# A change to a kernel

A Trainium2 kernel in raw Bass. Each change is traced through the code before it is run; then its result is given, and at the end why.

## The inputs

From the reference program:

~~~python
D_MODEL = 1024
BATCH = 1
SEQ = 256
DEPTH = 2
D_PLE = 256
HEAD_DIM = 64
FOX_WIDTH = D_MODEL // 2
FOX_HEADS = FOX_WIDTH // HEAD_DIM
HGRN_WIDTH = D_MODEL // 2
HGRN_HEADS = HGRN_WIDTH // HEAD_DIM
HGRN_KEY_DIM = HEAD_DIM
HGRN_VAL_DIM = HEAD_DIM
D_MIX = FOX_WIDTH + HGRN_WIDTH
IN_SPLIT_SIZES = (FOX_WIDTH, FOX_WIDTH, FOX_WIDTH, FOX_HEADS, HGRN_WIDTH, HGRN_WIDTH, HGRN_WIDTH, HGRN_WIDTH)
D_IN = sum(IN_SPLIT_SIZES)
IN_SPLIT_IDX = tuple(int(v) for v in np.cumsum(IN_SPLIT_SIZES)[:-1])
Q_BLOCK = 128
CHUNK = 64
D_FF = 2816
N_EXPERTS = 8
TOP_K = 2
D_EXPERT = 3584
N_DENSE = (DEPTH + 1) // 2
N_MOE = DEPTH // 2
EPS = 1e-6
kernel_name = "hybrid_fox_hgrn2_moe_ple_trunk"
_drawn_inputs = setup_inputs
def setup_inputs(seed: int = 0) -> dict:
    key = jax.random.key(seed)
    ks = jax.random.split(key, 21)
    def nrm(k, shape, scale):
        return jax.random.normal(k, shape, jnp.float32) * scale
    def gain(k, shape):
        return 1.0 + nrm(k, shape, 0.02)
    return {
        'x': nrm(ks[0], (BATCH, SEQ, D_MODEL), 1.0),
        'p': nrm(ks[1], (DEPTH, BATCH, SEQ, D_PLE), 1.0),
        'w_in': nrm(ks[2], (DEPTH, D_MODEL, D_IN), D_MODEL ** -0.5),
        'fox_gate_bias': 2.0 + nrm(ks[3], (DEPTH, FOX_HEADS), 0.5),
        'fox_out_gain': gain(ks[4], (DEPTH, FOX_WIDTH)),
        'hgrn_lb_logits': nrm(ks[5], (DEPTH, HGRN_WIDTH), 0.1),
        'hgrn_out_gain': gain(ks[6], (DEPTH, HGRN_WIDTH)),
        'w_out': nrm(ks[7], (DEPTH, D_MIX, D_MODEL), D_MIX ** -0.5),
        'mix_norm_gain': gain(ks[8], (DEPTH, D_MODEL)),
        'ffn_norm_gain': gain(ks[9], (DEPTH, D_MODEL)),
        'ple_norm_gain': gain(ks[10], (DEPTH, D_MODEL)),
        'w_ffn_gate': nrm(ks[11], (N_DENSE, D_MODEL, D_FF), D_MODEL ** -0.5),
        'w_ffn_up': nrm(ks[12], (N_DENSE, D_MODEL, D_FF), D_MODEL ** -0.5),
        'w_ffn_down': nrm(ks[13], (N_DENSE, D_FF, D_MODEL), D_FF ** -0.5),
        'w_router': nrm(ks[14], (N_MOE, D_MODEL, N_EXPERTS), D_MODEL ** -0.5),
        'w_exp_gate': nrm(ks[15], (N_MOE, N_EXPERTS, D_MODEL, D_EXPERT), D_MODEL ** -0.5),
        'w_exp_up': nrm(ks[16], (N_MOE, N_EXPERTS, D_MODEL, D_EXPERT), D_MODEL ** -0.5),
        'w_exp_down': nrm(ks[17], (N_MOE, N_EXPERTS, D_EXPERT, D_MODEL), D_EXPERT ** -0.5),
        'w_ple': nrm(ks[18], (DEPTH, D_PLE, D_MODEL), D_PLE ** -0.5),
        'w_ple_gate': nrm(ks[19], (DEPTH, D_MODEL, D_MODEL), D_MODEL ** -0.5),
        'final_norm_gain': gain(ks[20], (D_MODEL,)),
    }
def setup_inputs(seed=0):
    import zlib
    import numpy as np
    out = dict(_drawn_inputs(seed))
    spreads = {}
    factors = {'hgrn_out_gain': 4.846,
     'ple_norm_gain': 40.115,
     'final_norm_gain': 25.621,
     'ffn_norm_gain': 2.877,
     'fox_out_gain': 2.723}
    for name, (base, spread) in spreads.items():
        noise = np.random.default_rng([zlib.crc32(name.encode()), seed]).standard_normal(out[name].shape)
        drawn = base * np.exp(spread * noise) if base else spread * noise
        out[name] = __import__('jax').numpy.asarray(drawn.astype(out[name].dtype))
    for name, factor in factors.items():
        out[name] = (out[name] * factor).astype(out[name].dtype)
    return out
~~~

## The kernel

This version passes the check below. Parts that the changes do not touch are left out, as marked.

~~~python
from contextlib import ExitStack
import concourse.bass as bass
from concourse import mybir
P = 128
DEPTH = 2
SEQ = 256
TT = SEQ // P
D = 1024
KT = D // P
DPLE = 256
PKT = DPLE // P
HD = 64
NH = 8
# ... lines 14 to 17 left out
NE = 8
DEX = 3584
NC = 512
HALF = KT // 2
CHUNK = HALF * NC
RAW = 7
SPLIT = 3
FFR = (DFF + NC - 1) // NC
EXR = DEX // NC
OVER = (2 * SEQ) // (P + 1)
ITEMS = NE + OVER
# ... lines 29 to 40 left out
COL = dict(fq=0, fk=W, fv=2 * W, fg=3 * W, hq=3 * W + NH, hf=4 * W + NH, hi=5 * W + NH, hg=6 * W + NH)
IN_ORDER = ["hf", "hq", "fq", "fk", "fv", "hi", "hg"]
IN_TRANSPOSED = IN_ORDER[0:4]
ROW_NORM = lambda k: (k % 3) * DEPTH * KT + (k // 3) * KT
# ... lines 45 to 47 left out
EXP_ORDER = [("g", 0, 0), ("g", 0, 1), ("u", 0, 0), ("u", 0, 1)]
# ... lines 49 to 51 left out
EXP_LOADS = len(EXP_ORDER)
LO_DVE = 1408
# ... lines 54 to 72 left out
STATIC = static_chunks()
NSTATIC = len(STATIC)
TAIL = ple_chunks(1)
# ... lines 76 to 79 left out
def trunk(nc, x, p, w_in, fox_gate_bias, fox_out_gain, hgrn_lb_logits, hgrn_out_gain, w_out,
# ... lines 81 to 83 left out
    with ctx:
        def sb(name, shape, dt=F32):
            return ctx.enter_context(nc.sbuf_tensor(name, shape, dt))
        def sem(name):
            return ctx.enter_context(nc.semaphore(name))
        def sems(name, n):
            return [sem(f"{name}{i}") for i in range(n)]
        raw = sb("raw", [P, RAW, CHUNK])
        whi = sb("whi", [P, SPLIT, CHUNK], F32R)
        wlo = sb("wlo", [P, SPLIT, CHUNK], F32R)
        h = sb("h", [P, TT, D])
        un = sb("un", [P, TT, D])
# ... lines 96 to 100 left out
        vec = sb("vec", [P, P])
        rows = sb("rows", [P, P])
        ident = sb("ident", [P, P])
        masks = sb("masks", [P, NL, P])
        causal = sb("causal", [P, P])
        before = sb("before", [P, P])
# ... lines 107 to 153 left out
        uTe = region(0, KT, P)
        exs = [region(1024 + 512 * i, NC) for i in range(2)]
        exh = [region(2048 + 512 * i, NC) for i in range(2)]
        uTeh, uTel = uTh[:, :, 0:P], uTl[:, :, 0:P]
        exhT = [hTr[:, i, 0:NC].rearrange("p (c n) -> p c n", c=4) for i in range(2)]
        ye = region(4096, D)
        sel = region(5120, TT, P)
        selg = region(5376, TT, P)
        combT = region(5632, TT, P)
# ... lines 163 to 165 left out
        def bank(b, *shape):
            if len(shape) == 2:
                return psum[b][:, 0:shape[0] * shape[1]].rearrange("p (a b) -> p a b", a=shape[0])
            return psum[b][:, :]
# ... lines 170 to 180 left out
        topi = small[:, at[0]:at[0] + 2 * NE].bitcast(U32)
        at[0] += 2 * NE
        oh1, oh2, selected = stat(2 * NE), stat(2 * NE), stat(2 * NE)
        gdiff, gexp, g1, g2 = stat(TT), stat(TT), stat(TT), stat(TT)
        table = stat(5 * NE).rearrange("p (a b) -> p a b", a=5)
        tprod = stat(5 * NE).rearrange("p (a b) -> p a b", a=5)
        items = stat(5 * (ITEMS + 1)).rearrange("p (a b) -> p a b", a=5)
        over, nover, hot = stat(NE), stat(NE), stat(NE)
# ... lines 189 to 199 stand in the diff
        small_in = sem("small_in")
        wfg_in = sems("wfg_in", DEPTH)
        p_in = sems("p_in", DEPTH)
        fgain_in = sem("fgain_in")
        stored = sem("stored")
        consts = sem("consts")
        zeroed = sem("zeroed")
        vec_T = sem("vec_T")
        vec_ready = sem("vec_ready")
        dchain = sem("dchain")
        achain = sem("achain")
        NN = 3 * DEPTH + 1
        sq_done = sem("sq_done")
        ms_ready = sem("ms_ready")
        ry_ready = sem("ry_ready")
        un_ready = sem("un_ready")
        uT_psum = sem("uT_psum")
        tmp_ready = sem("tmp_ready")
        uh_ready = sem("uh_ready")
        uT_ready = sem("uT_ready")
        h_ready = {k: sem(f"h_ready{k}") for k in (1, 2, 3, 4, 6)}
        lb_max, lb_exp, lb_ready = sem("lb_max"), sem("lb_exp"), sem("lb_ready")
        fgp = sems("fgp", DEPTH)
        proj_a = sems("proj_a", DEPTH)
        proj_d = sems("proj_d", DEPTH)
        fg_abs, fg_exp, fg_ln, negc_ready = (sems(n, DEPTH) for n in ("fg_abs", "fg_exp", "fg_ln", "negc_ready"))
        en_ready, f_ready, logf_ready = (sems(n, DEPTH) for n in ("en_ready", "f_ready", "logf_ready"))
        arg_ready = sems("arg_ready", DEPTH)
        exp_ready = sems("exp_ready", DEPTH)
        xl_ready = sems("xl_ready", DEPTH)
        lev = sems("lev", DEPTH)
        lev_d = sems("lev_d", DEPTH)
        logits = sems("logits", DEPTH)
        nmax_ready = sems("nmax_ready", DEPTH)
        probs_ready = sems("probs_ready", DEPTH)
        pT_psum = sems("pT_psum", DEPTH)
        pT_ready = sems("pT_ready", DEPTH)
        hgrn_o = sems("hgrn_o", DEPTH)
        hgrn_c = sems("hgrn_c", DEPTH)
# ... lines 239 to 245 left out
        sel_ready, gath, etmp_ready, euh_ready, uTe_ready, comb_ps, comb_ready = (sem(n) for n in (
            "sel_ready", "gath", "etmp_ready", "euh_ready", "uTe_ready", "comb_ps", "comb_ready"))
        exsil, exh_ready, exT_ps, exT_hi, exT_ready = (sem(n) for n in ("exsil", "exh_ready", "exT_ps", "exT_hi", "exT_ready"))
        y_a, y_d, comb, hacc, mchain = (sem(n) for n in ("y_a", "y_d", "comb", "hacc", "mchain"))
# ... lines 250 to 252 left out
        def source(key):
            kind, l, c, hf = key
# ... lines 255 to 270 left out
        def as_k(v, k):
            return v.rearrange("p (k n) -> p k n", k=k)
        def fills(n):
            return n // RAW + 1
        def exp_filled(n, i):
            return filled[(NSTATIC + n) % RAW], i * (16 * EXP_LOADS // RAW) + 16 * fills(NSTATIC + n)
        def lo_part(engine, n, c0=0, c1=CHUNK):
            return engine.tensor_tensor(wlo[:, n % SPLIT, c0:c1], raw[:, n % RAW, c0:c1],
                                        whi[:, n % SPLIT, c0:c1].bitcast(F32), ALU.subtract)
        block = ctx.enter_context(nc.Block())
        @block.sync
        def _(sp):
            sp.dma_start(h[:, :, :], x[0].rearrange("(t p) d -> p t d", p=P)).then_inc(x_in, 16)
            sp.wait_ge(zeroed, 3)
            for k, g in enumerate((mix_norm_gain, ffn_norm_gain, ple_norm_gain)):
                r0 = k * DEPTH * KT
                sp.dma_start(rows[r0:r0 + DEPTH * KT, :], g.rearrange("l (k p) -> (l k) p", p=P)).then_inc(vec_in, 16)
            for l in range(DEPTH):
                r0 = ROW_OUT + l * KT
                sp.dma_start(rows[r0:r0 + NP, :], fox_out_gain[l].rearrange("(k p) -> k p", p=P)).then_inc(vec_in, 16)
                sp.dma_start(rows[r0 + NP:r0 + KT, :], hgrn_out_gain[l].rearrange("(k p) -> k p", p=P)).then_inc(vec_in, 16)
                sp.dma_start(rows[ROW_LB + l * NP:ROW_LB + (l + 1) * NP, :],
                             hgrn_lb_logits[l].rearrange("(k p) -> k p", p=P)).then_inc(vec_in, 16)
            for n, key in enumerate(STATIC):
                src = source(key)
                if n >= RAW:
                    sp.wait_ge(consumed, n - RAW + 1)
                sp.dma_start(as_k(raw[:, n % RAW, :], src.shape[1]), src).then_inc(filled[n % RAW], 16)
            sp.wait_ge(table_ready, 1)
            n_items = sp.value_load(item_expert[0:1, ITEMS:ITEMS + 1], min_val=NE, max_val=ITEMS)
            with sp.Fori(0, n_items) as i:
                e = sp.value_load(item_expert[0:1, bass.ds(i, 1)], min_val=0, max_val=NE - 1)
                for n, (kind, r, hf) in enumerate(EXP_ORDER):
                    sp.wait_ge(consumed, i * EXP_LOADS + (NSTATIC + n - RAW + 1))
                    if kind == "d":
                        r0 = r * NC + hf * 2 * P
                        src = w_exp_down[0, bass.ds(e, 1), r0:r0 + 2 * P, :]
                    else:
                        w = w_exp_gate if kind == "g" else w_exp_up
                        src = w[0, bass.ds(e, 1), hf * HALF * P:(hf + 1) * HALF * P, r * NC:(r + 1) * NC]
                    s = (NSTATIC + n) % RAW
                    sp.dma_start(as_k(raw[:, s, :], 2 if kind == "d" else HALF),
                                 src.rearrange("a (k p) n -> p (a k) n", p=P)).then_inc(filled[s], 16)
# ... lines 314 to 320 stand in the diff
            sp.wait_ge(stored, 16 * TT)
        @block.gpsimd
        def _(pool):
            nz = 0
            for t in (rows, wfg, bias, ident, masks, before, pick):
                v = t[:, :, :] if len(t.shape) == 3 else t[:, :]
                nc.gpsimd.memset(v, 0.0).then_inc(zeroed, 1)
                nz += 1
# ... lines 329 to 336 left out
            nc.gpsimd.affine_select(out=ident[:, :], in_=ident[:, :], compare_op=ALU.not_equal, fill=1.0,
# ... lines 338 to 361 left out
            for n in range(NSTATIC):
                pool.wait_ge(hi_a, n + 1)
                lo_part(nc.gpsimd, n).then_inc(lo_s, 1)
            pool.wait_ge(table_ready, 1)
            n_items = pool.value_load(item_expert[0:1, ITEMS:ITEMS + 1], min_val=NE, max_val=ITEMS)
            with pool.Fori(0, n_items) as i:
                for n in range(EXP_LOADS):
                    pool.wait_ge(hi_a, i * EXP_LOADS + (NSTATIC + n + 1))
# ... lines 370 to 376 stand in the diff
            def link(ins):
                chain[0] += 1
                ins.then_inc(achain, 1)
                act.wait_ge(achain, chain[0])
            act.wait_ge(zeroed, 3)
            def load_wfg(l):
                src = rows_of(w_in[l], 0, KT, COL["fg"], NH)
                for c0 in (0, HD):
                    act.dma_start(wfg[:, :, c0:c0 + NH], src).then_inc(wfg_in[l], 16)
# ... lines 386 to 405 left out
            def hi_upto(m):
                while ahead[0] <= min(m, NSTATIC - 1):
                    n = ahead[0]
                    act.wait_ge(filled[n % RAW], 16 * fills(n))
                    if n >= SPLIT:
                        act.wait_ge(consumed, n - SPLIT + 1)
                    nc.scalar.activation(whi[:, n % SPLIT, :], raw[:, n % RAW, :], ACT.Copy).then_inc(hi_a, 1)
# ... lines 413 to 419 left out
            def mixer(l):
# ... lines 421 to 436 left out
                for j, (to, name, c) in enumerate(dest):
                    u = 5 + j
                    end = done(("in", l, name, c if name in IN_TRANSPOSED else 1))
# ... lines 440 to 450 left out
                for u, unit in enumerate(UNITS):
# ... lines 452 to 460 left out
                    if u == 0:
                        for tt in range(TT):
                            act.wait_ge(hgrn_o[l], tt + 1)
                            nc.scalar.activation(un[:, tt, W:2 * W], bank(2 + tt), ACT.Copy).then_inc(hgrn_c[l], 1)
# ... lines 465 to 467 left out
                for half in range(2):
# ... lines 469 to 474 left out
                    nc.scalar.activation(sq, un[:, :, c0:c0 + W], ACT.Square).then_inc(hsq[l], 1)
                    inv_root(hm, hln, hy, hry[l], (hms[l], half + 1))
                hi_parts(TURN_MIX[l])
            def pT_out(l, u):
                act.wait_ge(pT_psum[l], u + 1)
                if u >= 2:
                    act.wait_ge(fox_o[l], u - 1)
                nc.scalar.activation(probsT[u % 2], bank(SBANK[u], 4, P), ACT.Copy).then_inc(pT_ready[l], 1)
            def ple(l, ready, gate_in, c):
                hi_upto(c + 2)
                act.wait_ge(pT_ps[l], 1)
                nc.scalar.activation(pT[0], bank(0, PKT, SEQ), ACT.Copy).then_inc(pT_hi[l], 1)
                norm(3 * l + 2, ready, c + 1)
                for jj, j in enumerate(GORDER):
# ... lines 489 to 495 stand in the diff
            nc.scalar.activation(lbb, lba, ACT.Exp).then_inc(lb_exp, 1)
            norm(0, lambda t: act.wait_ge(x_in, 16), -1)
            mixer(0)
            norm(1, lambda t: act.wait_ge(h_ready[1], 2 * TT), STATIC.index(("out", 0, 1, 1)))
            load_wfg(1)
            load_p(0)
            def silu(r):
                n = ff_halves(r) * NC // 2
                end = done(("fg", 0, r, ff_halves(r) - 1))
                hi_upto(end + 1)
                for t in range(TT):
                    act.wait_ge(consumed, end)
# ... lines 508 to 510 left out
            def hidden_hi(r):
                nt = 2 * ff_halves(r)
                hi_upto(done(("fg", 0, r + 1, 0) if r + 1 < FFR else ("fu", 0, r, ff_halves(r) - 1)) + 1)
                for t in range(TT):
                    act.wait_ge(ffT_ps, 2 * r + t + 1)
                    nc.scalar.activation(ffT[0][:, t, 0:nt, :], bank(2 + t, 4, P)[:, 0:nt, :], ACT.Copy).then_inc(ffT_hi, 1)
# ... lines 517 to 525 left out
            def gate_in(n):
                end = done(("pg", 0, n, 1))
                hi_upto(end + 1)
                act.wait_ge(consumed, end)
            ple(0, lambda t: act.wait_ge(h_ready[2], 2 * TT), gate_in, STATIC.index(("pe", 0, 0, 0)) - 1)
            norm(3, lambda t: act.wait_ge(h_ready[3], 2 * TT), STATIC.index(("pg", 0, 1, 1)))
            mixer(1)
            norm(4, lambda t: act.wait_ge(h_ready[4], 2 * TT), NSTATIC - 1)
            load_p(1)
            act.wait_ge(rdiff, 1)
# ... lines 536 to 582 stand in the diff
        def _(dve):
            V = nc.vector
            chain = [0]
            def link(ins):
                chain[0] += 1
                ins.then_inc(dchain, 1)
                dve.wait_ge(dchain, chain[0])
            def refine(v, y, t):
                link(V.tensor_tensor(t, y, y, ALU.mult))
                link(V.tensor_tensor(t, t, v, ALU.mult))
                link(V.tensor_scalar(t, t, -0.5, 1.5, ALU.mult, ALU.add))
                link(V.tensor_tensor(y, y, t, ALU.mult))
            def norm_stats(k):
                dve.wait_ge(sq_done, k * TT + TT)
                V.tensor_scalar(ms, ssq, 1.0 / D, EPS, ALU.mult, ALU.add).then_inc(ms_ready, 1)
# ... lines 598 to 600 left out
            def norm(k):
                norm_stats(k)
                for t in range(TT):
                    V.tensor_scalar(un[:, t, :], h[:, t, :], ry[:, t:t + 1], None, ALU.mult).then_inc(un_ready, 1)
                gains(TURN_NORM[k], ROW_NORM(k))
            def gains(turn, row):
                for j in range(2 * TT):
                    t, q = j // 2, j % 2
                    dve.wait_ge(uT_psum, 4 * turn + j + 1)
                    g = vec[:, row + 4 * q:row + 4 * q + 4].unsqueeze(2).to_broadcast([P, 4, P])
                    V.tensor_tensor(uT[:, 4 * q:4 * q + 4, t * P:(t + 1) * P], bank(4 + j, 4, P), g,
                                    ALU.mult).then_inc(tmp_ready, 1)
                for j in range(2 * TT):
                    s = (slice(None), slice(4 * (j % 2), 4 * (j % 2) + 4), slice(j // 2 * P, (j // 2 + 1) * P))
                    dve.wait_ge(uh_ready, 4 * turn + j + 1)
                    V.tensor_tensor(uTl[s], uT[s], uTh[s].bitcast(F32), ALU.subtract).then_inc(uT_ready, 1)
            def add_out(l, ready):
                for j, (t, n) in enumerate([(0, 0), (1, 0), (0, 1), (1, 1)]):
                    dve.wait_ge(consumed, done(("out", l, n, 1)))
                    hv_ = h[:, t, n * NC:(n + 1) * NC]
                    V.tensor_tensor(hv_, bank(j), hv_, ALU.add).then_inc(ready, 1)
# ... lines 622 to 624 left out
            def mixer(l):
# ... lines 626 to 704 left out
                def head_norm(half):
                    c0 = W if half == 0 else 0
                    v = un[:, :, c0:c0 + W]
                    if half == 1:
                        dve.wait_ge(probs_ready[l], 2 * NH)
                        link(V.reciprocal(rinv, rsum))
                        for t in range(TT):
                            dve.wait_ge(fox_o[l], 2 if t == 0 else len(UNITS))
                            r = rinv[:, t * NH:(t + 1) * NH].unsqueeze(2).to_broadcast([P, NH, HD])
                            V.tensor_tensor(un[:, t, 0:W].rearrange("p (h d) -> p h d", h=NH), bank(2 + t, NH, HD), r,
                                            ALU.mult).then_inc(fox_n[l], 1)
                    dve.wait_ge(hsq[l], half + 1)
                    link(V.tensor_reduce(hm, sq.rearrange("p t (h d) -> p (t h) d", d=HD), AX, ALU.add))
                    V.tensor_scalar(hm, hm, 1.0 / HD, EPS, ALU.mult, ALU.add).then_inc(hms[l], 1)
# ... lines 719 to 721 left out
                    for t in range(TT):
                        vt = v[:, t, :].rearrange("p (h d) -> p h d", h=NH)
                        y = hy[:, t * NH:(t + 1) * NH].unsqueeze(2).to_broadcast([P, NH, HD])
                        if half == 0:
                            link(V.tensor_tensor(vt, vt, y, ALU.mult))
                            V.tensor_tensor(v[:, t, :], v[:, t, :], hgate[:, t, :], ALU.mult).then_inc(mix_ready[l], 1)
                        else:
                            if t == 0:
                                dve.wait_ge(fox_n[l], TT)
                            V.tensor_tensor(vt, vt, y, ALU.mult).then_inc(mix_ready[l], 1)
                dve.wait_ge(proj_a[l], 12)
                head_norm(0)
# ... lines 734 to 743 stand in the diff
                    s = slice(n * NC, (n + 1) * NC)
                    link(V.tensor_tensor(prod[:, t, s], bank(j), sig[:, t, s], ALU.mult))
                    V.tensor_tensor(h[:, t, s], h[:, t, s], prod[:, t, s], ALU.add).then_inc(h_ready[3 * l + 3], 1)
            dve.wait_ge(vec_T, 1)
            V.tensor_copy(vec[:, :], bank(0)[:, 0:P]).then_inc(vec_ready, 1)
            dve.wait_ge(vec_ready, 1)
            l0, l1 = (vec[:, ROW_LB + l * NP:ROW_LB + (l + 1) * NP] for l in range(2))
            link(V.tensor_tensor(lbc, l0, l1, ALU.max))
# ... lines 752 to 755 left out
            link(V.tensor_tensor(lbc, lbb[:, 0:NP], lbb[:, NP:2 * NP], ALU.add))
            link(V.reciprocal(lbc, lbc))
            link(V.memset(lb[:, 0, :], 0.0))
            link(V.tensor_tensor(lb[:, 1, :], lbb[:, NP:2 * NP], lbc, ALU.mult))
            link(V.tensor_scalar(oml[:, :, :], lb[:, :, :], -1.0, 1.0, ALU.mult, ALU.add))
# ... lines 761 to 764 left out
            def hidden(r):
                n = ff_halves(r) * NC // 2
                for t in range(TT):
                    dve.wait_ge(ffsil, 2 * r + t + 1)
                    dve.wait_ge(consumed, done(("fu", 0, r, ff_halves(r) - 1)))
                    V.tensor_tensor(ffh[t][:, 0:n], bank(2 + t)[:, 0:n], ffs[t][:, 0:n], ALU.mult).then_inc(ffh_ready, 1)
# ... lines 771 to 779 left out
            for j in range(4):
                t, n = j // 2, j % 2
                dve.wait_ge(consumed, done(("fd", 0, FFR - 1, ff_halves(FFR - 1) - 1)))
                hv_ = h[:, t, n * NC:(n + 1) * NC]
                V.tensor_tensor(hv_, bank(4 + j), hv_, ALU.add).then_inc(h_ready[2], 1)
# ... lines 785 to 797 left out
            for t in range(TT):
                c = slice(t * NE, (t + 1) * NE)
                link(V.tensor_scalar(oh1[:, c], iota[:, 0:NE], topf[:, t * NE:t * NE + 1], None, ALU.is_equal))
                link(V.tensor_scalar(oh2[:, c], iota[:, 0:NE], topf[:, t * NE + 1:t * NE + 2], None, ALU.is_equal))
            V.tensor_tensor(selected, oh1, oh2, ALU.add).then_inc(sel_count, 1)
            dve.wait_ge(rexp, 1)
            link(V.tensor_scalar(g1, gexp, 1.0, None, ALU.add))
            link(V.reciprocal(g1, g1))
            link(V.tensor_tensor(g2, gexp, g1, ALU.mult))
            for t in range(TT):
                c = slice(t * NE, (t + 1) * NE)
                link(V.tensor_scalar(oh1[:, c], oh1[:, c], g1[:, t:t + 1], None, ALU.mult))
                link(V.scalar_tensor_tensor(table[:, 2 + t, :], oh2[:, c], g2[:, t:t + 1], oh1[:, c], ALU.mult, ALU.add))
            link(V.tensor_copy(table[:, 4, :], iota[:, 0:NE]))
            dve.wait_ge(ranks, 1)
            dve.wait_ge(sel_count, 1)
            for t in range(TT):
                c = slice(t * NE, (t + 1) * NE)
                link(V.scalar_tensor_tensor(table[:, t, :], bank(1)[:, c], 1.0, selected[:, c], ALU.add, ALU.mult))
# ... lines 817 to 822 stand in the diff
                link(V.tensor_tensor(hot, hot, over, ALU.mult))
                link(V.tensor_tensor(tprod, table, hot.unsqueeze(1).to_broadcast([P, 5, NE]), ALU.mult))
                link(V.tensor_reduce(items[:, :, NE + n], tprod, AX, ALU.add))
            link(V.tensor_scalar(items[:, 0:2, NE:ITEMS], items[:, 0:2, NE:ITEMS], -float(P), None, ALU.add))
            V.tensor_scalar(items[:, 4, ITEMS:ITEMS + 1], nover[:, NE - 1:NE], float(NE), None, ALU.add).then_inc(hacc, 1)
            dve.wait_ge(hacc, 1)
# ... lines 829 to 877 stand in the diff
                link(V.tensor_scalar(fout[:, t, :], h[:, t, :], ry[:, t:t + 1], None, ALU.mult))
                V.tensor_tensor(fout[:, t, :], fout[:, t, :], fgain, ALU.mult).then_inc(out_ready, 1)
        @block.tensor
        def _(pe):
            T = nc.tensor
            def norm(k):
                for t in range(TT):
                    pe.wait_ge(un_ready, k * TT + t + 1)
                    transposes(t)
            def transposes(t):
                for q in range(2):
                    for c in range(4):
                        last = T.transpose(bank(4 + 2 * t + q, 4, P)[:, c, :], un[:, t, (4 * q + c) * P:(4 * q + c + 1) * P], ident[:, :])
                    last.then_inc(uT_psum, 1)
            def product(o, sth, stl, mvh, mvl, start, stop):
                T.matmul(o, sth, mvh, start=start, stop=False)
                T.matmul(o, sth, mvl, start=False, stop=False)
                return T.matmul(o, stl, mvh, start=False, stop=stop)
# ... lines 896 to 901 left out
            def both_tiles(banks, w, hf, nk):
                wh, wl = w
                for t in range(TT):
                    s = slice(t * P, (t + 1) * P)
                    for k in range(nk):
                        kk = hf * HALF + k
                        last = product(banks[t], uTh[:, kk, s], uTl[:, kk, s], wh[:, k, :], wl[:, k, :],
                                       start=kk == 0, stop=kk == KT - 1)
                last.then_inc(consumed, 1)
            def mixer(l):
# ... lines 912 to 926 left out
                def transposed(name, c):
                    o = bank(begin(), 2, SEQ)
                    wh, wl = arrived(("in", l, name, c))
                    for m in range(2):
                        s = slice(m * P, (m + 1) * P)
                        for k in range(KT):
                            last = product(o[:, m, :], wh[:, k, s], wl[:, k, s], uTh[:, k, :], uTl[:, k, :],
                                           start=k == 0, stop=k == KT - 1)
                    last.then_inc(consumed, 1)
                def level(i):
# ... lines 937 to 944 left out
                    for t in range(TT if i < NL else 1):
                        for par in range(2):
# ... lines 947 to 949 left out
                            for m in range(NP):
                                last = T.matmul(b[:, m, :], left[r, m, ts_ * P:(ts_ + 1) * P],
# ... lines 952 to 958 left out
                for k in range(KT):
                    last = T.matmul(bank(b)[:, 0:SEQ], wfg[:, k, :], uT[:, k, :], start=k == 0, stop=k == KT - 1)
# ... lines 961 to 976 left out
                for u, (t, par, heads) in enumerate(UNITS):
# ... lines 978 to 983 left out
                    for i, hd in enumerate(heads):
                        o = bank(SBANK[u])[:, i * n:(i + 1) * n]
                        T.matmul(o, qT[r, hd // 2, t * P:(t + 1) * P], kT[r, hd // 2, 0:n], start=True, stop=False)
                        last = T.matmul(o, pick[r, hd, :], negc[r, 0:n], start=False, stop=True)
                    last.then_inc(logits[l], 1)
                for t in range(TT):
                    for hd in range(NH):
# ... lines 991 to 993 left out
                        last = T.matmul(o, scores[:, t, hd, :], hv[:, t, hd * HD:(hd + 1) * HD], start=t == 0, stop=True)
                    last.then_inc(hgrn_o[l], 1)
                def attend(u):
# ... lines 997 to 1001 left out
                    for i, hd in enumerate(heads):
                        for kt in range(nk):
                            last = T.matmul(bank(2 + t)[:, hd * HD:(hd + 1) * HD], probsT[u % 2][:, i * nk + kt, :],
# ... lines 1005 to 1007 left out
                for u, (t, par, heads) in enumerate(UNITS):
                    ph += len(heads)
                    pe.wait_ge(probs_ready[l], ph)
                    for c in range(4):
                        last = T.transpose(bank(SBANK[u], 4, P)[:, c, :], probs[u % 2][:, c * P:(c + 1) * P], ident[:, :])
# ... lines 1013 to 1023 left out
            def ple(l, chunk_in):
                pe.wait_ge(p_in[l], 16)
                for t in range(TT):
                    for k in range(PKT):
                        last = T.transpose(bank(0, PKT, SEQ)[:, k, t * P:(t + 1) * P], pn[:, t, k * P:(k + 1) * P], ident[:, :])
                last.then_inc(pT_ps[l], 1)
                wh, wl = chunk_in(0)
                pe.wait_ge(pT_rd[l], 1)
                for j in range(4):
                    s, c = slice(j // 2 * P, (j // 2 + 1) * P), slice(j % 2 * NC, (j % 2 + 1) * NC)
                    for k in range(PKT):
                        last = product(bank(j), pT[0][:, k, s], pT[1][:, k, s], wh[:, k, c], wl[:, k, c],
                                       start=k == 0, stop=k == PKT - 1)
                last.then_inc(consumed, 1)
                norm(3 * l + 2)
                pe.wait_ge(uT_ready, 4 * TURN_NORM[3 * l + 2] + 4)
                for n in range(2):
                    for hf in range(2):
                        both_tiles([bank(4 + 2 * t + n) for t in range(TT)], chunk_in(1 + 2 * n + hf), hf, HALF)
# ... lines 1043 to 1055 left out
            def turn_hidden(r):
                for t in range(TT):
                    pe.wait_ge(ffh_ready, 2 * r + t + 1)
                    for c in range(2 * ff_halves(r)):
                        last = T.transpose(bank(2 + t, 4, P)[:, c, :], ffh[t][:, c * P:(c + 1) * P], ident[:, :])
                    last.then_inc(ffT_ps, 1)
            def down(r):
                pe.wait_ge(ffT_ready, 2 * r + 2)
                for hf in range(ff_halves(r)):
                    wh, wl = arrived(("fd", 0, r, hf))
                    for c in range(2):
                        cc = 2 * hf + c
                        end = r == FFR - 1 and cc == 2 * ff_halves(r) - 1
                        for j in range(4):
                            t, s = j // 2, slice(j % 2 * NC, (j % 2 + 1) * NC)
                            last = product(bank(4 + j), ffT[0][:, t, cc, :], ffT[1][:, t, cc, :], wh[:, c, s], wl[:, c, s],
                                           start=r == 0 and cc == 0, stop=end)
                    last.then_inc(consumed, 1)
# ... lines 1074 to 1088 left out
            ple(0, lambda k: arrived(PLE0[k]))
# ... lines 1090 to 1095 left out
            for t in range(TT):
                for k in range(KT):
                    last = T.matmul(bank(0)[:, t * NE:(t + 1) * NE], uT[:, k, t * P:(t + 1) * P], wr[:, k, :], start=k == 0, stop=k == KT - 1)
            last.then_inc(rlog, 1)
            pe.wait_ge(sel_count, 1)
            s0, s1 = selected[:, 0:NE], selected[:, NE:2 * NE]
            one = ones[:, 0:P]
            T.matmul(bank(1)[:, 0:NE], before[:, :], s0, start=True, stop=True)
            T.matmul(bank(1)[:, NE:2 * NE], one, s0, start=True, stop=False)
            T.matmul(bank(1)[:, NE:2 * NE], before[:, :], s1, start=False, stop=True)
            T.matmul(bank(1)[:, 2 * NE:3 * NE], one, s0, start=True, stop=False)
# ... lines 1107 to 1150 stand in the diff
                            last = product(bank((0 if kind == "g" else 2) + r % 2), uTeh[:, kk, :], uTel[:, kk, :],
                                           wh[:, k, :], wl[:, k, :], start=kk == 0, stop=kk == KT - 1)
# ... lines 1153 to 1166 stand in the diff
UNITS = [(0, 0, [0, 2, 4, 6]), (0, 1, [1, 3, 5, 7]),
# ... lines 1168 to 1173 stand in the diff
        'mix_norm_gain', 'ffn_norm_gain', 'ple_norm_gain', 'w_ffn_gate', 'w_ffn_up', 'w_ffn_down', 'w_router',
        'w_exp_gate', 'w_exp_up', 'w_exp_down', 'w_ple', 'w_ple_gate', 'final_norm_gain']
_OUTS = [((1, SEQ, D), 'float32')]
def kernel(**inputs):
    import numpy as _np
    import concourse.bacc as _bacc
    from concourse import mybir as _mybir
    from concourse.bass_utils import run_bass_kernel_spmd as _run
    nc = _bacc.Bacc("TRN2", target_bir_lowering=False, num_devices=1, dynamic_dma_scratch_size=2048)
    arrays, args = {}, []
    for name in _INS:
        a = _np.ascontiguousarray(inputs[name])
        arrays[f"in_{name}_dram"] = a
        args.append(nc.dram_tensor(f"in_{name}_dram", a.shape, _mybir.dt.from_np(a.dtype), kind="ExternalInput").ap())
    for i, (shape, dtype) in enumerate(_OUTS):
        dt = _mybir.dt.from_np(_np.dtype(dtype))
        args.append(nc.dram_tensor(f"out_{i}_dram", shape, dt, kind="ExternalOutput").ap())
# ... lines 1191 to 1194 left out
~~~

## The check

Each version is built for the chip and then run in the instruction-level simulator with its race detector on. The run must end, and the outputs must be finite and agree with the reference within bounds. A version can fail by a data race, a semaphore race, a deadlock, NaN or inf, wrong values, a read of memory that it has not written, or a refusal by the build. The simulator fills memory that was never written with NaN and refuses most reads of bytes that still belong to an earlier tile. The race detector takes semaphore waits and drains, with what follows from them, as order. Queue order serves between TensorE's matmuls and transposes, except in the row-tile case below; on another engine it does not order a compute instruction's write after an earlier compute instruction's read, whatever the distance. It also counts as data races, when nothing orders them, two engines on one PSUM bank and 32-partition quadrant, reads included; two matmuls from different row tiles of one tiling mode into one bank and quadrant; and two Pool instructions in which different Q7 cores both read or both write the same 16 partitions, the cores being counted from each operand's start partition. A wait on an engine's compute instruction covers its earlier compute instructions. Most reads of SBUF or PSUM bytes last written under another tensor's name are refused, padding included.

## Change 1, to the kernel above

~~~diff
--- before.py
+++ after.py
@@ -189,11 +189,10 @@
         iitem = stat(4)
         assert at[0] <= 512
         filled = sems("filled", RAW)
-        tail_filled = sems("tail_filled", len(TAIL))
         hi_a = sem("hi_a")
         lo_s = sem("lo_s")
         lo_p, lo_d = sem("lo_p"), sem("lo_d")
-        lo_t = sem("lo_t")
+        y_half = sem("y_half")
         consumed = sem("consumed")
         x_in = sem("x_in")
         vec_in = sem("vec_in")
@@ -314,7 +313,7 @@
             for k, key in enumerate(TAIL):
                 src = source(key)
                 sp.wait_ge(consumed, n_items * EXP_LOADS + (NSTATIC - RAW + k + 1))
-                sp.dma_start(as_k(raw[:, (NSTATIC + k) % RAW, :], src.shape[1]), src).then_inc(tail_filled[k], 16)
+                sp.dma_start(as_k(raw[:, (NSTATIC + k) % RAW, :], src.shape[1]), src).then_inc(filled[(NSTATIC + k) % RAW], 16)
             for t in range(TT):
                 sp.wait_ge(out_ready, t + 1)
                 sp.dma_start(out[0, t * P:(t + 1) * P, :], fout[:, t, :]).then_inc(stored, 16)
@@ -370,7 +369,7 @@
                     lo_part(nc.gpsimd, NSTATIC + n, LO_DVE).then_inc(lo_p, 1)
             for k in range(len(TAIL)):
                 pool.wait_ge(hi_a, n_items * EXP_LOADS + (NSTATIC + k + 1))
-                lo_part(nc.gpsimd, NSTATIC + k).then_inc(lo_t, 1)
+                lo_part(nc.gpsimd, NSTATIC + k, LO_DVE).then_inc(lo_p, 1)
         @block.scalar
         def _(act):
             chain = [0]
@@ -489,7 +488,7 @@
                     t, n = j // 2, j % 2
                     gate_in(n)
                     nc.scalar.activation(sig[:, t, n * NC:(n + 1) * NC], bank(4 + j), ACT.Sigmoid).then_inc(ple_sig[l], 1)
-            def turn_hi(act, i, r):
+            def turn_hi(i, r):
                 act.wait_ge(exT_ps, i * EXR + (r + 1))
                 nc.scalar.activation(exhT[0], bank(4, 4, P), ACT.Copy).then_inc(exT_hi, 1)
             act.wait_ge(lb_max, 1)
@@ -536,47 +535,44 @@
             nc.scalar.activation(gexp, gdiff, ACT.Exp).then_inc(rexp, 1)
             act.wait_ge(table_ready, 1)
             n_items = act.value_load(item_expert[0:1, ITEMS:ITEMS + 1], min_val=NE, max_val=ITEMS)
+            def hi(n, i):
+                s = NSTATIC + n
+                act.wait_ge(*exp_filled(n, i))
+                act.wait_ge(consumed, i * EXP_LOADS + (s - SPLIT + 1))
+                nc.scalar.activation(whi[:, s % SPLIT, :], raw[:, s % RAW, :], ACT.Copy).then_inc(hi_a, 1)
+            def tokens_hi(i, q):
+                act.wait_ge(etmp_ready, i * 2 + (q + 1))
+                nc.scalar.activation(uTeh[:, 4 * q:4 * q + 4, :], uTe[:, 4 * q:4 * q + 4, :], ACT.Copy).then_inc(euh_ready, 1)
+            for n in range(SPLIT):
+                hi(n, 0)
+            for q in range(2):
+                tokens_hi(0, q)
             with act.Fori(0, n_items) as i:
-                def hi(n):
-                    s = NSTATIC + n
-                    act.wait_ge(*exp_filled(n, i))
-                    act.wait_ge(consumed, i * EXP_LOADS + (s - SPLIT + 1))
-                    nc.scalar.activation(whi[:, s % SPLIT, :], raw[:, s % RAW, :], ACT.Copy).then_inc(hi_a, 1)
-                for n in range(SPLIT):
-                    hi(n)
-                for q in range(2):
-                    act.wait_ge(etmp_ready, i * 2 + (q + 1))
-                    nc.scalar.activation(uTeh[:, 4 * q:4 * q + 4, :], uTe[:, 4 * q:4 * q + 4, :], ACT.Copy).then_inc(euh_ready, 1)
-                act.wait_ge(comb_ps, i + 1)
-                nc.scalar.activation(combT, bank(7)[:, 0:SEQ].rearrange("p (a b) -> p a b", a=TT), ACT.Copy).then_inc(comb_ready, 1)
                 for n, (kind, r, hf) in enumerate(EXP_ORDER):
                     if kind == "g" and hf == 0 and r >= 1:
-                        turn_hi(act, i, r - 1)
+                        turn_hi(i, r - 1)
                     if kind == "g" and hf == 1:
                         act.wait_ge(consumed, i * EXP_LOADS + (NSTATIC + n + 1))
                         nc.scalar.activation(exs[r % 2], bank(r % 2), ACT.Silu).then_inc(exsil, 1)
-                    if n + SPLIT < EXP_LOADS:
-                        hi(n + SPLIT)
-                    if kind == "u" and hf == 1 and r == EXR - 1:
-                        turn_hi(act, i, r)
-                act.wait_ge(consumed, i * EXP_LOADS + (NSTATIC + EXP_LOADS))
-                nc.scalar.activation(ye[:, 0:NC], bank(5), ACT.Copy).then_inc(y_a, 1)
+                    if n == COMB_AT:
+                        act.wait_ge(comb_ps, i + 1)
+                        nc.scalar.activation(combT, bank(7)[:, 0:SEQ].rearrange("p (a b) -> p a b", a=TT), ACT.Copy).then_inc(comb_ready, 1)
+                    if n == LAST_UP:
+                        tokens_hi(i + 1, 0)
+                        turn_hi(i, r)
+                    if n == EXP_LOADS - 1:
+                        act.wait_ge(y_half, i + 1)
+                        nc.scalar.activation(ye[:, 0:NC], bank(5), ACT.Copy).then_inc(y_a, 1)
+                    hi(n + SPLIT, i)
+                    if n == LAST_UP:
+                        tokens_hi(i + 1, 1)
             act.wait_ge(hacc, n_items * 4 + 1)
             act.dma_start(fgain, final_norm_gain.rearrange("(a d) -> a d", a=1).to_broadcast([P, D])).then_inc(fgain_in, 16)
-            def tail_hi(k):
-                s = NSTATIC + k
-                act.wait_ge(consumed, n_items * EXP_LOADS + (s - SPLIT + 1))
-                act.wait_ge(tail_filled[k], 16)
-                nc.scalar.activation(whi[:, s % SPLIT, :], raw[:, s % RAW, :], ACT.Copy).then_inc(hi_a, 1)
             def gate_in(n):
-                for k in ((3, 4) if n == 0 else ()):
-                    if tails[0] <= k:
-                        tail_hi(k)
-                        tails[0] = k + 1
+                if n == 0:
+                    for k in range(SPLIT, len(TAIL)):
+                        hi(k, n_items)
                 act.wait_ge(consumed, n_items * EXP_LOADS + (NSTATIC + 3 + 2 * n))
-            tails = [SPLIT]
-            for k in range(SPLIT):
-                tail_hi(k)
             ple(1, lambda t: None, gate_in, NSTATIC)
             norm(6, lambda t: act.wait_ge(h_ready[6], 2 * TT), NSTATIC)
         @block.vector
@@ -734,10 +730,11 @@
                 head_norm(1)
                 gains(TURN_MIX[l], ROW_OUT + l * KT)
                 add_out(l, h_ready[3 * l + 1])
-            def ple(l):
+            def ple(l, after_norm=lambda: None):
                 dve.wait_ge(pT_hi[l], 1)
                 V.tensor_tensor(pT[1], bank(0, PKT, SEQ), pT[0].bitcast(F32), ALU.subtract).then_inc(pT_rd[l], 1)
                 norm(3 * l + 2)
+                after_norm()
                 for jj, j in enumerate(GORDER):
                     t, n = j // 2, j % 2
                     dve.wait_ge(ple_sig[l], jj + 1)
@@ -817,6 +814,7 @@
                 link(V.tensor_scalar(table[:, t, :], table[:, t, :], -1.0, None, ALU.add))
             link(V.tensor_scalar(over, bank(1)[:, 2 * NE:3 * NE], float(P), None, ALU.is_gt))
             link(V.tensor_tensor_scan(nover, ones[:, 0:NE], over, 0.0, ALU.mult, ALU.add))
+            link(V.memset(items, -1.0))
             link(V.tensor_copy(items[:, :, 0:NE], table))
             for n in range(OVER):
                 link(V.tensor_scalar(hot, nover, float(n + 1), None, ALU.is_equal))
@@ -829,49 +827,62 @@
             V.tensor_copy(item_expert[:, :], items[:, 4, :]).then_inc(table_ready, 1)
             dve.wait_ge(table_ready, 1)
             n_items = dve.value_load(item_expert[0:1, ITEMS:ITEMS + 1], min_val=NE, max_val=ITEMS)
-            with dve.Fori(0, n_items) as i:
+            def select(i):
                 V.tensor_scalar(iitem.unsqueeze(2), items[:, 0:4, bass.ds(i, 1)], 1.0, None, ALU.mult).then_inc(mchain, 1)
                 dve.wait_ge(mchain, i * 3 + 1)
                 for t in range(TT):
                     V.tensor_scalar(sel[:, t, :], iota[:, :], iitem[:, t:t + 1], None, ALU.is_equal).then_inc(mchain, 1)
                     dve.wait_ge(mchain, i * 3 + (t + 2))
                     V.tensor_scalar(selg[:, t, :], sel[:, t, :], iitem[:, 2 + t:3 + t], None, ALU.mult).then_inc(sel_ready, 1)
-                def lo(n):
-                    if n < EXP_LOADS:
-                        dve.wait_ge(hi_a, i * EXP_LOADS + (NSTATIC + n + 1))
-                        lo_part(nc.vector, NSTATIC + n, 0, LO_DVE).then_inc(lo_d, 1)
-                for n in range(SPLIT):
-                    lo(n)
-                for q in range(2):
-                    dve.wait_ge(gath, i * 2 + (q + 1))
-                    row = ROW_NORM(4) + 4 * q
-                    g = vec[:, row:row + 4].unsqueeze(2).to_broadcast([P, 4, P])
-                    V.tensor_tensor(uTe[:, 4 * q:4 * q + 4, :], bank(q, 4, P), g, ALU.mult).then_inc(etmp_ready, 1)
+            def tokens(i, q):
+                dve.wait_ge(gath, i * 2 + (q + 1))
+                row = ROW_NORM(4) + 4 * q
+                g = vec[:, row:row + 4].unsqueeze(2).to_broadcast([P, 4, P])
+                V.tensor_tensor(uTe[:, 4 * q:4 * q + 4, :], bank(GATHER_BANKS[q], 4, P), g, ALU.mult).then_inc(etmp_ready, 1)
+            def tokens_lo(i):
                 for q in range(2):
                     s = slice(4 * q, 4 * q + 4)
                     dve.wait_ge(euh_ready, i * 2 + (q + 1))
                     V.tensor_tensor(uTel[:, s, :], uTe[:, s, :], uTeh[:, s, :].bitcast(F32), ALU.subtract).then_inc(uTe_ready, 1)
+            def lo(n, i):
+                dve.wait_ge(hi_a, i * EXP_LOADS + (NSTATIC + n + 1))
+                lo_part(nc.vector, NSTATIC + n, 0, LO_DVE).then_inc(lo_d, 1)
+            select(0)
+            for n in range(SPLIT):
+                lo(n, 0)
+            for q in range(2):
+                tokens(0, q)
+            tokens_lo(0)
+            with dve.Fori(0, n_items) as i:
                 def turn_lo(r):
                     dve.wait_ge(exT_hi, i * EXR + (r + 1))
                     V.tensor_tensor(exhT[1], bank(4, 4, P), exhT[0].bitcast(F32), ALU.subtract).then_inc(exT_ready, 1)
                 for n, (kind, r, hf) in enumerate(EXP_ORDER):
                     if kind == "g" and hf == 0 and r >= 1:
                         turn_lo(r - 1)
+                    if n == SELECT_AT:
+                        select(i + 1)
                     if kind == "u" and hf == 1:
                         dve.wait_ge(exsil, i * EXR + (r + 1))
                         dve.wait_ge(consumed, i * EXP_LOADS + (NSTATIC + n + 1))
                         V.tensor_tensor(exh[r % 2], bank(2 + r % 2), exs[r % 2], ALU.mult).then_inc(exh_ready, 1)
-                    lo(n + SPLIT)
-                turn_lo(EXR - 1)
+                    if n == LAST_UP:
+                        tokens(i + 1, 0)
+                        turn_lo(r)
+                    if n < EXP_LOADS - 1:
+                        lo(n + SPLIT, i)
+                    if n == LAST_UP:
+                        tokens(i + 1, 1)
+                        tokens_lo(i + 1)
                 dve.wait_ge(consumed, i * EXP_LOADS + (NSTATIC + EXP_LOADS))
                 V.tensor_copy(ye[:, NC:D], bank(6)).then_inc(y_d, 1)
-                for j in range(4):
-                    t, n = j // 2, j % 2
+                for j, (t, n) in enumerate(COMBINE):
                     dve.wait_ge(comb, i * 4 + (j + 1))
                     hv_ = h[:, t, n * NC:(n + 1) * NC]
-                    V.tensor_tensor(hv_, bank(j), hv_, ALU.add).then_inc(hacc, 1)
+                    V.tensor_tensor(hv_, bank(COMBINE_BANKS[j]), hv_, ALU.add).then_inc(hacc, 1)
+                lo(EXP_LOADS - 1 + SPLIT, i)
             dve.wait_ge(hacc, n_items * 4 + 1)
-            ple(1)
+            ple(1, lambda: [lo(k, n_items) for k in range(SPLIT, len(TAIL))])
             norm_stats(6)
             dve.wait_ge(fgain_in, 16)
             for t in range(TT):
@@ -1107,44 +1118,46 @@
             T.matmul(bank(1)[:, 2 * NE:3 * NE], one, s1, start=False, stop=True).then_inc(ranks, 1)
             pe.wait_ge(table_ready, 1)
             n_items = pe.value_load(item_expert[0:1, ITEMS:ITEMS + 1], min_val=NE, max_val=ITEMS)
+            def gather(i, q):
+                pe.wait_ge(sel_ready, i * 2 + 2)
+                for c in range(4):
+                    for t in range(TT):
+                        k = 4 * q + c
+                        last = T.matmul(bank(GATHER_BANKS[q], 4, P)[:, c, :], un[:, t, k * P:(k + 1) * P], sel[:, t, :],
+                                        start=t == 0, stop=t == 1)
+                last.then_inc(gath, 1)
+            for q in range(2):
+                gather(0, q)
             with pe.Fori(0, n_items) as i:
                 def chunk_in(n, k):
                     pe.wait_ge(lo_d, i * EXP_LOADS + (n + 1))
                     pe.wait_ge(lo_p, i * EXP_LOADS + (n + 1))
                     return parts(NSTATIC + n, k)
-                pe.wait_ge(sel_ready, i * 2 + 2)
-                pe.wait_ge(hacc, i * 4 + 1)
-                for q in range(2):
-                    for c in range(4):
-                        for t in range(TT):
-                            k = 4 * q + c
-                            last = T.matmul(bank(q, 4, P)[:, c, :], un[:, t, k * P:(k + 1) * P], sel[:, t, :], start=t == 0, stop=t == 1)
-                    last.then_inc(gath, 1)
-                for t in range(TT):
-                    last = T.transpose(bank(7)[:, t * P:(t + 1) * P], selg[:, t, :], ident[:, :])
-                last.then_inc(comb_ps, 1)
-                pe.wait_ge(uTe_ready, i * 2 + 2)
                 def turn(r):
                     pe.wait_ge(exh_ready, i * EXR + (r + 1))
                     for c in range(4):
                         last = T.transpose(bank(4, 4, P)[:, c, :], exh[r % 2][:, c * P:(c + 1) * P], ident[:, :])
                     last.then_inc(exT_ps, 1)
+                pe.wait_ge(uTe_ready, i * 2 + 2)
                 for n, (kind, r, hf) in enumerate(EXP_ORDER):
                     if kind == "d":
                         if hf == 0:
-                            if r == EXR - 1:
-                                turn(r)
                             pe.wait_ge(exT_ready, i * EXR + (r + 1))
                         wh, wl = chunk_in(n, 2)
-                        for c in range(2):
+                        end = n == EXP_LOADS - 1
+                        for c, q in ([(c, q) for q in range(2) for c in range(2)] if end else
+                                     [(c, q) for c in range(2) for q in range(2)]):
                             cc = 2 * hf + c
-                            for q in range(2):
-                                s = slice(q * NC, (q + 1) * NC)
-                                last = product(bank(5 + q), exhT[0][:, cc, :], exhT[1][:, cc, :], wh[:, c, s], wl[:, c, s],
-                                               start=r == 0 and cc == 0, stop=r == EXR - 1 and cc == 3)
+                            s = slice(q * NC, (q + 1) * NC)
+                            last = product(bank(5 + q), exhT[0][:, cc, :], exhT[1][:, cc, :], wh[:, c, s], wl[:, c, s],
+                                           start=r == 0 and cc == 0, stop=end and c == 1)
+                            if end and (c, q) == (1, 0):
+                                last.then_inc(y_half, 1)
                     else:
                         if hf == 0 and r >= 2:
                             pe.wait_ge(exh_ready, i * EXR + (r - 1))
+                        if (kind, r, hf) == ("u", 0, 0):
+                            pe.wait_ge(hacc, i * 4 + 1)
                         wh, wl = chunk_in(n, HALF)
                         for k in range(HALF):
                             kk = hf * HALF + k
@@ -1153,14 +1166,24 @@
                     last.then_inc(consumed, 1)
                     if kind == "g" and hf == 0 and r >= 1:
                         turn(r - 1)
-                pe.wait_ge(comb_ready, i + 1)
+                    if n == COMB_AT:
+                        for t in range(TT):
+                            last = T.transpose(bank(7)[:, t * P:(t + 1) * P], selg[:, t, :], ident[:, :])
+                        last.then_inc(comb_ps, 1)
+                    if n == LAST_UP:
+                        pe.wait_ge(comb_ready, i + 1)
+                        gather(i + 1, 0)
+                        turn(r)
+                        gather(i + 1, 1)
+                pe.wait_ge(etmp_ready, i * 2 + 4)
                 pe.wait_ge(y_a, i + 1)
-                pe.wait_ge(y_d, i + 1)
-                for j in range(4):
-                    t, n = j // 2, j % 2
-                    T.matmul(bank(j), combT[:, t, :], ye[:, n * NC:(n + 1) * NC], start=True, stop=True).then_inc(comb, 1)
+                for j, (t, n) in enumerate(COMBINE):
+                    if n == 1 and t == 0:
+                        pe.wait_ge(y_d, i + 1)
+                    T.matmul(bank(COMBINE_BANKS[j]), combT[:, t, :], ye[:, n * NC:(n + 1) * NC], start=True, stop=True).then_inc(comb, 1)
             def tail_in(k):
-                pe.wait_ge(lo_t, k + 1)
+                pe.wait_ge(lo_d, n_items * EXP_LOADS + (k + 1))
+                pe.wait_ge(lo_p, n_items * EXP_LOADS + (k + 1))
                 return parts(NSTATIC + k, PKT if k == 0 else HALF)
             pe.wait_ge(hacc, n_items * 4 + 1)
             ple(1, tail_in)
@@ -1168,6 +1191,12 @@
          (1, 0, [0, 2]), (1, 1, [1, 3]), (1, 0, [4, 6]), (1, 1, [5, 7])]
 SBANK = [4, 5, 6, 7, 0, 1]
 GORDER = [0, 2, 1, 3]
+COMB_AT = 4
+LAST_UP = EXP_ORDER.index(("u", EXR - 1, 1))
+SELECT_AT = LAST_UP - 4
+GATHER_BANKS = [1, 7]
+COMBINE = [(0, 0), (1, 0), (0, 1), (1, 1)]
+COMBINE_BANKS = [3, 1, 7, 2]
 ZEROED = 10
 CONSTS = 7 + 2 * len(LEVELS)
 _INS = ['x', 'p', 'w_in', 'fox_gate_bias', 'fox_out_gain', 'hgrn_lb_logits', 'hgrn_out_gain', 'w_out',
~~~

### Trace

1. Hunks, in the diff's order.
 - Semaphores: `tail_filled` and `lo_t` go, `y_half` comes.
 - Sync: the tail loads increment `filled[(NSTATIC + k) % RAW]`.
 - Pool: the tail low parts start at `LO_DVE` and increment `lo_p`.
 - Scalar: `turn_hi` loses an argument. `hi(n, i)` and `tokens_hi(i, q)` are hoisted, with three chunks and two token halves before the loop. The comb copy moves to `n == COMB_AT`, the `ye` copy waits on `y_half`, and `tail_hi` with its `tails` guard goes.
 - Vector: `ple` gains `after_norm`. `V.memset(items, -1.0)` is added, and `select`, `tokens`, `tokens_lo` and `lo` are pipelined one item ahead.
 - Tensor: `gather` uses banks 1 and 7, the comb transposes move to n = 4, the last turn follows LAST_UP, the last chunk is q-major, combine uses banks 3, 1, 7, 2, and `tail_in` waits on `lo_d` and `lo_p`.
 - Constants for all of these.

2. Do the shared counts still line up? EXR = 7, and six chunks for each r give EXP_LOADS = 42, a multiple of RAW = 7 and of SPLIT = 3. `exp_filled(42, i)` is slot NSTATIC % 7 with i\*96 + 16\*(fills(NSTATIC) + 6), which equals chunk 0 of trip i+1. On the last trip it is tail load 0 on the same semaphore, as the new Sync line increments it. Vector issues 3 `lo` before the loop and 41 + 1 in each trip, so it has made 42\*n_items + 3 when the loop ends. `tail_in(0..2)` is covered, and k = 3, 4 come from `after_norm`. The counts agree.

3. Does `select(i + 1)` read valid data on the last trip? OVER = 512 // 129 = 3, ITEMS = 11, and `items` has 12 columns. With n_items = 8 it reads column 8: zeros minus 128, so nothing equals iota. With n_items = 11 it reads column 11, where rows 0 to 3 hold -1 from the new memset. `sel` becomes zeros, finite and in bounds. `mchain` stands at 3(i+1) before `select(i+1)`, and the waits follow at +1, +2, +3.

4. Does `select(i+1)` overwrite what Tensor still reads? It runs at SELECT_AT, after Vector has waited `consumed` for an earlier u chunk. That lies beyond the gather of trip i and the selg transposes at n = 4. The same wait orders Vector's own reads of `iitem`, through `sel_ready`.

5. PSUM bank 1. `gather(i+1, 0)` writes it after chunk LAST_UP. Its last reader is Silu for r = 5, covered by `exh_ready` in `turn(5)`. Combine reuses banks 1 and 7 after `pe.wait_ge(etmp_ready, i * 2 + 4)`, and the tokens made up to then number 2 + 2(i+1) = 2i+4. Bank 7: comb transposes at n = 4 come after `hacc` (waited at u,0,0) and `uTe_ready`, and the next gather comes after `comb_ready`. Banks 2 and 3 are written only after the `hacc` wait, and bank 0 is no longer a combine bank. These hold.

6. The order of d(5) against u(6,1) sits in left-out lines 49 to 51. If d(5) lies before LAST_UP, `turn(6)` finds bank 4 free through `exT_ready`, and `exhT` is free through its `exT_ps`. The printed lines do not settle it.

7. The last chunk runs (0,0), (1,0), (0,1), (1,1). Bank 5 ends at (1,0), which increments `y_half`, and Scalar then copies bank 5 while Tensor writes bank 6. The banks are different, and `stop` falls on c == 1 of each. `ye[:, 0:NC]` is safe from the previous combine because `y_half` is a later Tensor instruction.

8. Deadlock at LAST_UP? Tensor: chunk, gather 0, turn, gather 1. Vector: exh, tokens 0, turn_lo, lo(42), tokens 1, tokens_lo. Scalar: tokens_hi 0, turn_hi, hi(42), tokens_hi 1. Each wait meets an increment earlier in the other streams. `lo(44)` comes after the adds, and `hi(44)` needs only chunk 41 consumed. No cycle.

9. The tail on Scalar. The removed guard read `if tails[0] <= k:` followed by `tails[0] = k + 1`, so each of chunks 3 and 4 was converted once. Now `gate_in` has `if n == 0:` and `for k in range(SPLIT, len(TAIL)): hi(k, n_items)`. How often is it called with n = 0? In `ple`, `for jj, j in enumerate(GORDER)` with `t, n = j // 2, j % 2` and `gate_in(n)`. GORDER = [0, 2, 1, 3] gives n = 0, 0, 1, 1, so twice.

10. First call (j = 0): hi(3) and hi(4) write whi slots (NSTATIC+3) % 3 and (NSTATIC+4) % 3. Then comes `consumed` >= n_items\*42 + NSTATIC + 3, meaning tail chunks 0, 1 and 2 are consumed, and the sigmoid of bank 4.
 Second call (j = 2): hi(3) again. Its `filled` wait is already met. Its `consumed` wait is n_items\*42 + NSTATIC + 1, also already met. The activation therefore writes `whi[:, (NSTATIC+3) % 3, :]` a second time.

11. Who reads that slot then? Tensor's `chunk_in(3)` goes on from chunk 2 straight into the chunk 3 products, which read `wh` in that slot; they are consumed only at NSTATIC + 4, which Scalar has not waited for. Vector's `lo(3, n_items)` and Pool's tail `lo_part` also read it, freed by the first `hi_a`. None of them signals Scalar before the second write, since the preceding wait covers chunks 0 to 2 only. The same holds for chunk 4 in the next slot: its second `hi` waits only for chunk 1 consumed. Reads on three engines and a write on Scalar have no order between them.

12. Could the extra `hi_a` increments matter first? They come from one engine in order and only exceed the last waited value, so no wait depends on them. The rewritten bytes are the same values, so wrong numbers would be secondary. The race detector judges order rather than content.

13. After the loop, does the unread `tokens_lo(n_items)` clash with norm(5)? `y_d` follows it on Vector, Tensor waits `y_d`, and `comb` and `hacc` follow. That closes it.

14. Weighing: the loop pipelining holds in the printed lines, with one dependence on an unseen order. The doubled conversion in `gate_in(0)` is present on every schedule, with no wait between the second write of `whi` and the readers of tail chunks 3 and 4. The build should be untroubled and the loop should run. The forecast is a data race on `whi` in the second PLE block.

Verdict before the run: it fails with a data race (chance of passing: 4 in 100).

### Result

The version failed with a data race.

~~~text
RaceCondition: Single-core race (core 0)
WRITE(whi) without proper synchronization with prior op READ(whi) which is PE instruction #7441, but this WRITE is only synchronized with PE instructions through #7426.
Prior Instruction I-7262 :  PE Matmult out=[dt.float32@bank7_set:[[512, 128], [1, 512]]] in=[dt.float32r@whi_set+4096:[[6144, 128], [1, 512]], dt.float32r@uTl_set+128:[[2048, 128], [1, 128]]] start_tensor_calc=False stop_tensor_calc=False tile_size=(128, 128) tile_position=(0, 0) 
Current Instruction I-1933 : ACT Activation wait:S[consumed]>=R[Activation_tmp_1918] out=[dt.float32r@whi_set+4096:[[6144, 128], [1, 2048]]] in=[dt.float32@raw_set:[[14336, 128], [1, 2048]], 0, 1, 0] func=ActivationFunctionType.Copy  update:S[hi_a]++1
~~~

## Trying a fix

Steps 9 to 11 found this. The write is Scalar's second `hi(3, n_items)` in `gate_in(0)`: slot 2 of `whi`, raw slot 0. PE #7441 is the fifteenth chunk 3 matmul after #7426, where chunk 2 is consumed. Each late chunk must be converted exactly once.

~~~diff
--- before.py
+++ after.py
@@ -569,8 +569,8 @@
             act.wait_ge(hacc, n_items * 4 + 1)
             act.dma_start(fgain, final_norm_gain.rearrange("(a d) -> a d", a=1).to_broadcast([P, D])).then_inc(fgain_in, 16)
+            late = list(range(SPLIT, len(TAIL)))
             def gate_in(n):
-                if n == 0:
-                    for k in range(SPLIT, len(TAIL)):
-                        hi(k, n_items)
+                while late:
+                    hi(late.pop(0), n_items)
                 act.wait_ge(consumed, n_items * EXP_LOADS + (NSTATIC + 3 + 2 * n))
             ple(1, lambda t: None, gate_in, NSTATIC)
~~~

The list is emptied by the first `gate_in` call, where n = 0, so tail chunks 3 and 4 are each converted once, after chunks 0 and 1 are consumed, and later calls only wait. The `lo_d`, `lo_p` and `filled` counts stay as traced, and `hi_a` loses only its two surplus increments. What remains is a race in the final norm or an aliased region that the stopped run had not reached; no printed line points to one. Chance of passing: 88 in 100.

The patched version passed the check.

The passing run bears out the forecast: no further race showed in the final norm or an aliased region, though the patched version was not run on a chip. The patch cures the fault, since the second conversions of both late tail chunks are gone. It adds no wait and keeps the change's shared `hi`, counts and pipelined loop. It gives up only the test on `n`.

## Why change 1 failed

The deciding rule comes from the check: a write must be ordered after earlier reads of the same bytes on another engine by waits or drains, or by what follows from them, whatever values it writes. In the kernel before the change, the `tails` guard protected these lines by making the second call with n = 0 convert nothing.

On a chip, harm is unlikely (not run). No load replaces those `raw` slots, so the same Copy writes the same bytes again.

The trace in hindsight. The forecast was right, by the real cause. Steps 9 to 11 decided it, and they hold. The message shows the doubled write of chunk 3; the one of chunk 4 is not named, and the repair removes it too.

Step 6 leaves the place of d(5) open, because it rests on left-out lines, and step 8 rests on the same unseen order. The patched version has the same loop, and its run shows that the check accepts that order together with the new banks and the waits at LAST_UP. The `items` memset passed with them, but no run tested it alone.

To carry over. When a run-once guard inside a callback is replaced by a test on an argument, count the calls that share that argument value. For each repeated write, find the waits or drains that order it against the readers of the first, directly or through another engine.
